# A change to a kernel

A Trainium2 kernel in raw Bass. Each change is traced through the code before it is run; then its result is given, and at the end why.

## The reference

~~~python
import jax, jax.numpy as jnp
from jax import lax
import numpy as np
D_MODEL = 1024
BATCH = 1
SEQ = 2048
DEPTH = 1
D_MIX = D_MODEL
D_POOL = D_MIX // 2
POOL_WINDOWS = (2, 4, 8, 16)
N_POOL_GROUPS = len(POOL_WINDOWS)
POOL_GROUP = D_POOL // N_POOL_GROUPS
D_CONV = D_MIX - D_POOL
CONV_WIDTH = 3
D_PROJ = D_POOL + 3 * D_CONV
N_EXPERTS = 16
N_EXPERT_GROUPS = 4
EXPERTS_PER_GROUP = N_EXPERTS // N_EXPERT_GROUPS
TOP_K = 2
D_EXPERT = D_MODEL // 2
EXPERT_BLOCK = 128
ALPHA = float((2 * DEPTH) ** 0.25)
BETA = float((8 * DEPTH) ** -0.25)
LN_EPS = 1e-5
kernel_name = "hybrid_pool_conv_grouped_moe_deepnorm"
def layer_norm(x, g, b):
    xf = x.astype(jnp.float32)
    mu = jnp.mean(xf, axis=-1, keepdims=True)
    xc = xf - mu
    var = jnp.mean(xc * xc, axis=-1, keepdims=True)
    return (xc * lax.rsqrt(var + LN_EPS) * g + b).astype(x.dtype)
def causal_multiscale_pool(v, pool_w, pool_scale):
    bsz, s, _ = v.shape
    vf = v.astype(jnp.float32)
    csum = jnp.cumsum(vf, axis=1)
    n_avail = jnp.arange(1, s + 1, dtype=jnp.float32)
    outs = []
    for g, win in enumerate(POOL_WINDOWS):
        sl = slice(g * POOL_GROUP, (g + 1) * POOL_GROUP)
        cg = csum[..., sl]
        prev = jnp.pad(cg, ((0, 0), (win, 0), (0, 0)))[:, :s]
        mean = (cg - prev) / jnp.minimum(n_avail, float(win))[None, :, None]
        outs.append(mean - vf[..., sl])
    pooled = jnp.stack(outs, axis=2).astype(v.dtype)
    mixed = jnp.einsum("bsgc,gcd->bsgd", pooled, pool_w).reshape(bsz, s, D_POOL)
    return mixed * pool_scale
def gated_short_conv(gate_b, gate_c, u, conv_w, conv_b):
    z = gate_c * u
    y = lax.conv_general_dilated(
        z, conv_w[:, None, :], window_strides=(1,), padding=[(CONV_WIDTH - 1, 0)],
        dimension_numbers=("NWC", "WIO", "NWC"), feature_group_count=D_CONV)
    return gate_b * (y + conv_b)
def hybrid_mixer(h, w_in, pool_w, pool_scale, conv_w, conv_b, w_out):
    proj = h @ w_in
    v = proj[..., :D_POOL]
    gb = proj[..., D_POOL:D_POOL + D_CONV]
    gc = proj[..., D_POOL + D_CONV:D_POOL + 2 * D_CONV]
    u = proj[..., D_POOL + 2 * D_CONV:]
    pool_out = causal_multiscale_pool(v, pool_w, pool_scale)
    conv_out = gated_short_conv(gb, gc, u, conv_w, conv_b)
    return jnp.concatenate([pool_out, conv_out], axis=-1) @ w_out
def grouped_moe(x, w_router, router_bias, w1, w3, w2):
    t, d = x.shape
    probs = jax.nn.softmax((x @ w_router).astype(jnp.float32), axis=-1)
    sel = probs + router_bias.astype(jnp.float32)
    grp_score = lax.top_k(sel.reshape(t, N_EXPERT_GROUPS, EXPERTS_PER_GROUP), 2)[0].sum(-1)
    gidx = jnp.argmax(grp_score, axis=-1)
    gmask = jnp.arange(N_EXPERT_GROUPS)[None, :] == gidx[:, None]
    emask = jnp.repeat(gmask, EXPERTS_PER_GROUP, axis=1)
    _, eidx = lax.top_k(jnp.where(emask, sel, -jnp.inf), TOP_K)
    gate = jnp.take_along_axis(probs, eidx, axis=-1)
    gate = gate / jnp.sum(gate, axis=-1, keepdims=True)
    m = t * TOP_K
    flat_e = eidx.reshape(m).astype(jnp.int32)
    flat_tok = jnp.arange(m, dtype=jnp.int32) // TOP_K
    order = jnp.argsort(flat_e, stable=True)
    e_sorted = flat_e[order]
    counts = jnp.bincount(flat_e, length=N_EXPERTS)
    starts = jnp.cumsum(counts) - counts
    padded = ((counts + EXPERT_BLOCK - 1) // EXPERT_BLOCK) * EXPERT_BLOCK
    pend = jnp.cumsum(padded)
    pstarts = pend - padded
    rank = jnp.arange(m, dtype=jnp.int32) - starts[e_sorted]
    dest_sorted = (pstarts[e_sorted] + rank).astype(jnp.int32)
    dest = jnp.zeros((m,), jnp.int32).at[order].set(dest_sorted)
    n_rows = ((m + EXPERT_BLOCK - 1) // EXPERT_BLOCK + N_EXPERTS) * EXPERT_BLOCK
    n_blocks = n_rows // EXPERT_BLOCK
    xbuf = jnp.zeros((n_rows, d), x.dtype).at[dest].set(x[flat_tok])
    blk_start = jnp.arange(n_blocks, dtype=jnp.int32) * EXPERT_BLOCK
    blk_e = jnp.minimum(jnp.searchsorted(pend, blk_start, side="right"), N_EXPERTS - 1)
    def expert_block(args):
        xb, e = args
        hid = jax.nn.silu(xb @ w1[e]) * (xb @ w3[e])
        return hid @ w2[e]
    ybuf = lax.map(expert_block, (xbuf.reshape(n_blocks, EXPERT_BLOCK, d), blk_e))
    ybuf = ybuf.reshape(n_rows, d)
    y = ybuf[dest].reshape(t, TOP_K, d) * gate[..., None].astype(x.dtype)
    return jnp.sum(y, axis=1)
def setup_inputs(seed: int = 0) -> dict:
    key = jax.random.key(seed)
    ks = jax.random.split(key, 20)
    f32 = jnp.float32
    nrm = lambda k, shape: jax.random.normal(k, shape, f32)
    return {
        "x": nrm(ks[0], (BATCH, SEQ, D_MODEL)),
        "ln_in_g": 1.0 + 0.02 * nrm(ks[1], (D_MODEL,)),
        "ln_in_b": 0.02 * nrm(ks[2], (D_MODEL,)),
        "w_in": nrm(ks[3], (DEPTH, D_MODEL, D_PROJ)) * D_MODEL ** -0.5,
        "pool_w": nrm(ks[4], (DEPTH, N_POOL_GROUPS, POOL_GROUP, POOL_GROUP)) * POOL_GROUP ** -0.5,
        "pool_scale": 1.0 + 0.1 * nrm(ks[5], (DEPTH, D_POOL)),
        "conv_w": nrm(ks[6], (DEPTH, CONV_WIDTH, D_CONV)) * CONV_WIDTH ** -0.5,
        "conv_b": 0.02 * nrm(ks[7], (DEPTH, D_CONV)),
        "w_out": nrm(ks[8], (DEPTH, D_MIX, D_MODEL)) * (D_MIX ** -0.5 * BETA),
        "ln1_g": 1.0 + 0.02 * nrm(ks[9], (DEPTH, D_MODEL)),
        "ln1_b": 0.02 * nrm(ks[10], (DEPTH, D_MODEL)),
        "w_router": nrm(ks[11], (D_MODEL, N_EXPERTS)) * D_MODEL ** -0.5,
        "router_bias": 0.01 * nrm(ks[12], (N_EXPERTS,)),
        "exp_w1": nrm(ks[13], (DEPTH, N_EXPERTS, D_MODEL, D_EXPERT)) * D_MODEL ** -0.5,
        "exp_w3": nrm(ks[14], (DEPTH, N_EXPERTS, D_MODEL, D_EXPERT)) * D_MODEL ** -0.5,
        "exp_w2": nrm(ks[15], (DEPTH, N_EXPERTS, D_EXPERT, D_MODEL)) * (D_EXPERT ** -0.5 * BETA),
        "ln2_g": 1.0 + 0.02 * nrm(ks[16], (DEPTH, D_MODEL)),
        "ln2_b": 0.02 * nrm(ks[17], (DEPTH, D_MODEL)),
    }
def reference(x, ln_in_g, ln_in_b, w_in, pool_w, pool_scale, conv_w, conv_b, w_out,
              ln1_g, ln1_b, w_router, router_bias, exp_w1, exp_w3, exp_w2, ln2_g, ln2_b):
    bsz, s, d = x.shape
    h = layer_norm(x, ln_in_g, ln_in_b)
    for l in range(DEPTH):
        mix = hybrid_mixer(h, w_in[l], pool_w[l], pool_scale[l], conv_w[l], conv_b[l], w_out[l])
        h = layer_norm(ALPHA * h + mix, ln1_g[l], ln1_b[l])
        ffn = grouped_moe(h.reshape(bsz * s, d), w_router, router_bias,
                          exp_w1[l], exp_w3[l], exp_w2[l]).reshape(bsz, s, d)
        h = layer_norm(ALPHA * h + ffn, ln2_g[l], ln2_b[l])
    return h
_drawn_inputs = setup_inputs
def setup_inputs(seed=0):
    import zlib
    import numpy as np
    out = dict(_drawn_inputs(seed))
    spreads = {}
    factors = {}
    for name, (base, spread) in spreads.items():
        noise = np.random.default_rng([zlib.crc32(name.encode()), seed]).standard_normal(out[name].shape)
        drawn = base * np.exp(spread * noise) if base else spread * noise
        out[name] = __import__('jax').numpy.asarray(drawn.astype(out[name].dtype))
    for name, factor in factors.items():
        out[name] = (out[name] * factor).astype(out[name].dtype)
    return out
~~~

## The kernel

This version passes the check below. Parts that the changes do not touch are left out, as marked.

~~~python
from contextlib import ExitStack
import numpy as np
import concourse.bass as bass
import concourse.mybir as mybir
F32 = mybir.dt.float32
F32R = mybir.dt.float32r
F16 = mybir.dt.float16
I32 = mybir.dt.int32
U32 = mybir.dt.uint32
ACT = mybir.ActivationFunctionType
ALU = mybir.AluOpType
AX = mybir.AxisListType
P = 128
SEQ = 2048
D = 1024
KT = D // P
CHUNK = 512
# ... lines 18 to 24 left out
NE = 16
NEG = 4
EPG = NE // NEG
DE = 512
FT = DE // P
# ... lines 30 to 35 left out
EU = 6
# ... lines 37 to 39 left out
CAP = SEQ // P
COLS = NE * CAP
NONE = float(SEQ)
ROW = D + NE
# ... lines 44 to 54 left out
    def link(self, ins):
        self.need(self.mark(ins))
def carry(eng, sem):
    eng.sem_inc(sem, 1)
def build(nc, x, ln_in_g, ln_in_b, w_in, pool_w, pool_scale, conv_w, conv_b, w_out, ln1_g, ln1_b,
          w_router, router_bias, exp_w1, exp_w3, exp_w2, ln2_g, ln2_b, out):
    h0_dram = nc.dram_tensor("h0_scratch", (SEQ, D), F32).ap()
    h1_dram = nc.dram_tensor("h1_scratch", (SEQ, ROW), F32).ap()
# ... lines 63 to 69 left out
    with ExitStack() as ctx:
# ... lines 71 to 74 left out
        def aligned(name, to):
            gap = (to - (nc.sbuf_base + 31) // 32 * 32) % PHASE
            if gap:
                sb(name, [P, gap // 4])
        ring_hi = sb("ring_hi", [P, RING, UNIT], F32R)
        ring_hi_end = nc.sbuf_base
        ring_at = ring_hi_end - 4 * RING * UNIT
        ring_lo = sb("ring_lo", [P, RING, UNIT], F32R)
        ring_lo_end = nc.sbuf_base
        stage = sb("stage", [P, 2, UNIT])
        ident = sb("ident", [P, P])
        iota_c = sb("iota_c", [P, COLS], F16)
        upper = sb("upper", [P, P], F16)
        ones = sb("ones", [P, P], F16)
        lists = sb("lists", [P, 2, COLS], F16)
        seen = sb("seen", [P, NE], F16)
        ids = sb("ids", [P, NT])
        bias_bc = sb("bias_bc", [P, NE])
        tri = sb("tri", [P, EPG, EPG])
        small = sb("small", [P, 64])
        small_at = nc.sbuf_base - 4 * 64
        stats = small[:, 0:12].rearrange("p (a b) -> p a b", a=2)
        mv, vareps, rstd, half = small[:, 12:14], small[:, 14:15], small[:, 15:16], small[:, 16:17]
        mv_1, vareps_1, rstd_1 = small[:, 28:30], small[:, 30:31], small[:, 31:32]
        gate_0, lack = small[:, 17:18], small[:, 18:19]
        gat_0 = nc.alloc_sbuf_tensor_at("gat_0", [P, 1], U32, offset=small_at + 4 * 24)
        ARENA = 15488
        aligned("arena_pad", ring_at)
        arena = sb("arena", [P, ARENA])
        arena_at = nc.sbuf_base - 4 * ARENA
        LOW = ARENA - (EU - 2) * UNIT
        class Place:
            def __init__(self, at=arena_at, end=arena_at + 4 * LOW):
                self.at, self.end = at, end
            def __call__(self, name, shape, dt=F32):
# ... lines 110 to 112 left out
                t = nc.alloc_sbuf_tensor_at(name, shape, dt, offset=self.at)
# ... lines 114 to 144 left out
        class Routing:
            def __init__(self, c, work, keep, rows, cols):
# ... lines 147 to 188 left out
        xg = lo_7("xg", [P, ROW])
        whole = lo_7("whole", [P, 2 * COLS], F16)
# ... lines 191 to 195 left out
        nblk = r("nblk", [P, NE])
# ... lines 197 to 229 left out
        by_col = e("by_col", [P, COLS, 3], U32)
# ... lines 231 to 233 left out
        gat_now = e("gat_now", [P, 1], U32)
# ... lines 235 to 246 left out
        acc = [ctx.enter_context(nc.psum_tensor(f"acc{i}", [P, 512], F32)) for i in range(4)]
        aux = ctx.enter_context(nc.psum_tensor("aux", [P, 512], F32))
        tp = [ctx.enter_context(nc.psum_tensor(f"tp{i}", [P, 4, P], F32)) for i in range(2)]
        logits = ctx.enter_context(nc.psum_tensor("logits", [P, 512], F32))
# ... lines 251 to 259 left out
        s_cset = sem("const_set")
        s_pw = sem("pool_w_split")
        s_stage = [sem(f"stage{j}_in") for j in range(EU)]
# ... lines 263 to 319 left out
        s_gn = sem("gather_index")
# ... lines 321 to 340 left out
        s_plist = sem("columns_ready")
# ... lines 342 to 357 left out
        def _(sp):
            def load_mixer(j):
                if j < 8:
                    s0 = 2 if j % 2 == 0 else 0
                    dst = stage[:, j % 2, :].rearrange("p (k s c) -> p k s c", k=KT, s=2)
                    for i in range(2):
                        sp.dma_start(dst[:, :, i], w_in_v[:, :, s0 + i, j // 2, :]).then_inc(s_stage[j % 2], 16)
                else:
                    n, b = divmod(j - 8, 2)
                    dst = stage[:, j % 2, :].rearrange("p (a r c) -> p a r c", a=2, r=2)
                    for i in range(2):
                        sp.dma_start(dst[:, i], w_out_v[:, b, n, i]).then_inc(s_stage[j % 2], 16)
# ... lines 370 to 385 left out
            def load_expert(ex, j):
                v = (w1_v, w3_v, w2_v)[j // 2]
                kts = v.shape[3] // 2
                src = v[ex // NEG, ex % NEG, :, (j % 2) * kts:(j % 2 + 1) * kts, :]
                dst = staged(j)[:, 0, :].rearrange("p (k c) -> p k c", k=kts)
                sp.dma_start(dst, src).then_inc(s_stage[j], 16)
# ... lines 392 to 401 left out
            for ex in range(1, NE):
                for j in range(EU):
# ... lines 404 to 408 left out
        def _(pe):
            def three(dst, w_hi, w_lo, x_hi, x_lo, start, stop):
                nc.tensor.matmul(dst, w_hi, x_hi, start=start, stop=False)
                nc.tensor.matmul(dst, w_hi, x_lo, start=False, stop=False)
                return nc.tensor.matmul(dst, w_lo, x_hi, start=False, stop=stop)
            def unit_cols(slot, lo, n):
                return [a[:, slot, lo:lo + n] for a in (ring_hi, ring_lo)]
            def section(slot, which, bank, cols=slice(0, CHUNK)):
                for k in range(KT):
                    w = unit_cols(slot, (2 * k + which) * P, P)
                    mm = three(acc[bank][:, cols], *w, ht_v[0][:, k, cols], ht_v[1][:, k, cols], k == 0, k == KT - 1)
                return mm
            def first_units():
                for h in range(2):
                    pe.wait_ge(s_trlo, 4 * h + 4)
                    for j in range(2):
                        pe.wait_ge(s_lo, j + 1)
                        for which in range(2):
                            mm = section(j, which, 2 * j + which, slice(h * 2 * P, (h + 1) * 2 * P))
                            if h == 1:
                                mm.then_inc(s_sec[2 * j + which], 1)
                            elif j == 1:
                                tr_tile(0, 2 + which)
            def transpose_tile(rows, sem_out, banks=tp):
                for b in range(2):
                    for q in range(4):
                        k = 4 * b + q
                        mm = nc.tensor.transpose(banks[b][:, q, :], rows[:, k * P:(k + 1) * P], ident[:])
                    mm.then_inc(sem_out, 1)
            def tr_tile(c, t):
                pe.wait_ge(s_h, c * TPC + t + 1)
                if not (isinstance(c, int) and c == 0 and t < 2):
                    pe.wait_ge(s_trlo, (c * TPC + (2 if c == 0 else t)) * 2)
                if t == 0 and c > 1:
                    pe.wait_ge(s_h1tc, (c - 1) * TPC * 2)
                transpose_tile(hres[:, t, :] if isinstance(c, int) and c == 0 else hrow[:, t % 2, :], s_tr,
                               first_banks[t] if isinstance(c, int) and c == 0 else tp)
            def pool_map(c, g):
                if isinstance(c, int) and c == 0 and g == 0:
# ... lines 448 to 450 left out
                if not (isinstance(c, int) and c == 0 and g == 0):
# ... lines 452 to 461 left out
            def route_tile(c, t):
                pe.wait_ge(s_h1tc, (c * TPC + t + 1) * 2)
                tile = (c * TPC + t)
                dst = logits[:, bass.ds(tile * NE, NE)]
                for k in range(KT):
                    mm = nc.tensor.matmul(dst, h1t[:, k, :], wr[:, k, :], start=(k == 0), stop=(k == KT - 1))
                mm.then_inc(s_log, 1)
# ... lines 469 to 471 left out
            def ranks(c, last=False):
# ... lines 473 to 483 left out
                mm = nc.tensor.matmul(before, upper[:], rm[:].rearrange("p t e -> p (t e)"), start=False, stop=True)
                if last:
                    nc.tensor.matmul(counts, ones[:], seen[:], start=True, stop=False)
                    for t in range(TPC):
                        mm = nc.tensor.matmul(counts, ones[:], rm[:, t, :], start=False, stop=t == TPC - 1)
                mm.then_inc(s_pre, 1)
# ... lines 490 to 493 left out
            def list_tiles(c):
                if c == LAST:
                    pe.wait_ge(s_xtlo, 2)
                for k in range(2):
                    pe.wait_ge(s_hot, 2 * c + k + 1)
                    for t in range(TPC):
                        mm = nc.tensor.matmul(aux[:, k * COLS:(k + 1) * COLS], rt[c].hot_r[:, k, t, :],
                                              rt[c].hot_c[:, k, t, :], start=t == 0, stop=t == TPC - 1)
                mm.then_inc(s_lst, 1)
            def chunk(c, first, last):
# ... lines 504 to 527 left out
                def half(j, t, n, b):
                    for a in range(2):
                        for q in range(2):
# ... lines 531 to 533 left out
                            mm = three(acc[t][:], *w, *xs, b == 0 and a == 0 and q == 0, b == 1 and a == 1 and q == 1)
                    if b == 1:
                        mm.then_inc(s_out, 1)
                    return mm
                for j in range(8, 10 if last else CU):
# ... lines 539 to 546 left out
                    for t in range(TPC):
# ... lines 548 to 551 left out
                        mm = half(j, t, n, b)
# ... lines 553 to 558 left out
                    if b == 0:
                        mm.then_inc(s_used, 1)
# ... lines 561 to 577 left out
            pe.wait_ge(s_cset, 1)
# ... lines 579 to 584 left out
            def h1_last(t):
# ... lines 586 to 590 left out
                for b in range(2):
                    for q in range(4):
                        k = 4 * b + q
                        mm = nc.tensor.transpose(last_banks[t % 2][b][:, q, :], hres[:, t, k * P:(k + 1) * P], ident[:])
                    mm.then_inc(s_h1t, 1)
            def route_last(t):
                pe.wait_ge(s_h1tc, (LAST * TPC + t + 1) * 2)
                tile = LAST * TPC + t
                for k in range(KT):
                    mm = nc.tensor.matmul(logits[:, tile * NE:(tile + 1) * NE], (h1t, h1t_b)[t % 2][:, k, :], wr[:, k, :],
                                          start=(k == 0), stop=(k == KT - 1))
                mm.then_inc(s_log, 1)
# ... lines 603 to 612 left out
            def up(e_of, which, used, xt=(xt_hi, xt_lo)):
                for h in range(2):
                    pe.wait_ge(s_elo[which], e_of * 2 + h + 1)
                    for q in range(4):
                        k = 4 * h + q
                        xs = unit_cols(2 * which + h, q * 512, 512)
                        mm = three(acc[which][:], xt[0][:, k, :], xt[1][:, k, :], *xs,
                                   k == 0, k == KT - 1)
                mm.then_inc(used, 1)
            def down(e_of, rows_of=None):
                for h in range(2):
# ... lines 624 to 626 left out
                    for q in range(2):
                        k = 2 * h + q
                        for n in range(2):
                            xs = unit_cols(4 + h, q * 1024 + n * 512, 512)
                            mm = three(acc[2 + n][:], ht_hi[:, k, :], ht_lo[:, k, :], *xs,
                                       k == 0, k == FT - 1)
                mm.then_inc(s_w2, 1)
            def down_last():
                for h in range(2):
                    pe.wait_ge(s_elo[2], (NE - 1) * 2 + h + 1)
                for n in range(2):
                    for k in range(FT):
                        xs = unit_cols(4 + k // 2, (k % 2) * 1024 + n * 512, 512)
                        mm = three(acc[2 + n][:], ht_hi[:, k, :], ht_lo[:, k, :], *xs, k == 0, k == FT - 1)
                    mm.then_inc((s_y0, s_w2)[n], 1)
            def hid_tile(b, bank=aux[:].rearrange("p (q t) -> p q t", t=P)):
# ... lines 643 to 645 left out
                for q in range(FT):
                    mm = nc.tensor.transpose(bank[:, q, :], hid[:, q * P:(q + 1) * P], ident[:])
                mm.then_inc(s_htr, 1)
# ... lines 649 to 662 left out
            pe.wait_ge(s_plist, 1)
# ... lines 664 to 683 left out
        def _(act):
# ... lines 685 to 727 left out
            def alpha_h1(c, t):
# ... lines 729 to 732 left out
                act.dma_start(sum_dram[bass.ds((c * TPC + t) * P, P), :], hres[:, t, :]).then_inc(s_ahout[t], 16)
            def res_load(c, t):
                act.wait_ge(s_ahout[t], c * 16)
                act.wait_ge(s_h0out[t], c * 16)
                act.dma_start(hres[:, t, :], h0_dram[bass.ds((c * TPC + t) * P, P), :]).then_inc(s_hres[t], 16)
# ... lines 738 to 839 left out
            def gate_col(b, e_of):
                act.wait_ge(s_gat, b * 16 + 16)
                nc.scalar.copy(gate[:, bass.ds(b, 1)], xg[:, bass.ds(e_of + D, 1)]).then_inc(s_gcol, 1)
# ... lines 843 to 897 left out
        def _(dve):
            ch = Chain(dve, s_dve)
            V = nc.vector
            def split_lo(slot_in, count, slot):
                dve.wait_ge(s_hi, count)
                hi, lo = (a[:, slot:slot + 1, :] for a in (ring_hi, ring_lo))
                V.tensor_tensor(lo, staged(slot_in), hi.bitcast(F32), ALU.subtract).then_inc(s_lo, 1)
# ... lines 905 to 909 left out
            def norm_stats(rows, mv=mv, vareps=vareps):
# ... lines 911 to 914 left out
                V.tensor_scalar(vareps[:], mv[:, 1:2], EPS, None, ALU.add).then_inc(s_ve, 1)
            def norm_rows(n, rows, g, b, done, mv=mv, rstd=rstd):
                ch.link(V.scalar_tensor_tensor(out=rows, in0=rows, scalar=mv[:, 0:1], in1=g, op0=ALU.subtract, op1=ALU.mult))
                dve.wait_ge(s_rstd, n + 1)
                V.scalar_tensor_tensor(out=rows, in0=rows, scalar=rstd[:], in1=b, op0=ALU.mult, op1=ALU.add).then_inc(done, 1)
            def ln_h(c, t, n):
                if isinstance(c, int) and c == 0:
                    rows = hres[:, t, :]
                    dve.wait_ge(s_x0[t], 16)
                else:
                    rows = hrow[:, t % 2, :]
# ... lines 926 to 928 left out
            def ln_h1(c, t, n):
                rows = hres[:, t, :]
# ... lines 931 to 940 left out
            def z_rows(c, g):
# ... lines 942 to 944 left out
                V.tensor_tensor(zext[:, 2:], zext[:, 2:], acc[0][:], ALU.mult).then_inc(s_z, 1)
                dve.wait_ge(s_z, c * NG + g + 1)
                V.tensor_copy(zhist[:, g, :], zext[:, CHUNK:]).then_inc(s_free[0], 1)
            def pool_rows(c, g):
# ... lines 949 to 956 left out
                src, k = vext, 1
# ... lines 958 to 961 left out
                for i in range(levels):
                    dst = bufs[i % 2]
                    lo = 2 * k - 1
                    ch.link(V.tensor_tensor(dst[:, lo:n], src[:, lo:n], src[:, lo - k:n - k], ALU.add))
                    src, k = dst, 2 * k
# ... lines 967 to 977 left out
            def pooled_split(c, g):
                dve.wait_ge(s_pohi, c * NG + g + 1)
                V.tensor_tensor(mix_v[1][:, g, :], sum_a[:, HIST:], mix_v[0][:, g, :].bitcast(F32),
                                ALU.subtract).then_inc(s_polo, 1)
            def gate_rows(c, g):
                dve.wait_ge(s_sec[3], c * NG + g + 1)
                V.tensor_tensor(cacc[:], cacc[:], acc[3][:], ALU.mult).then_inc(s_cv, 1)
            def conv_lo(c, g):
                dve.wait_ge(s_cvhi, c * NG + g + 1)
                V.tensor_tensor(mix_v[1][:, NG + g, :], cacc[:], mix_v[0][:, NG + g, :].bitcast(F32),
                                ALU.subtract).then_inc(s_mix, 1)
            def pool_mix_lo(c, g):
                dve.wait_ge(s_pmhi, c * NG + g + 1)
                V.scalar_tensor_tensor(out=mix_v[1][:, g, :], in0=aux[:], scalar=ps[:, g:g + 1],
                                       in1=mix_v[0][:, g, :].bitcast(F32), op0=ALU.mult,
                                       op1=ALU.subtract).then_inc(s_mix, 1)
            def residual(c, n, t):
# ... lines 995 to 1001 left out
                V.scalar_tensor_tensor(out=cols, in0=cols, scalar=ALPHA, in1=acc[t][:], op0=ALU.mult,
                                       op1=ALU.add).then_inc(s_res, 1)
            def first_expert_lo(j):
                dve.wait_ge(s_ehi[j // 2], j % 2 + 1)
                V.tensor_tensor(ring_lo[:, j:j + 1, :], staged(j), ring_hi[:, j:j + 1, :].bitcast(F32),
                                ALU.subtract).then_inc(s_elo[j // 2], 1)
# ... lines 1008 to 1038 left out
            def route_mask(c):
# ... lines 1040 to 1053 left out
                V.scalar_tensor_tensor(out=tgi(r.mask), in0=r.glost[:].unsqueeze(3).to_broadcast(G4), scalar=-1.0,
                                       in1=tgi(r.top), op0=ALU.is_lt, op1=ALU.mult).then_inc(s_mask, 1)
# ... lines 1056 to 1059 left out
                V.tensor_tensor(r.gates[:].rearrange("p t (i g) -> p t g i", g=NEG), tgi(r.prob),
                                r.gden[:].unsqueeze(2).unsqueeze(3).to_broadcast(G4), ALU.mult).then_inc(s_gates, 1)
# ... lines 1062 to 1084 left out
            def take_lists(c):
                dve.wait_ge(s_lst, c + 1)
                flat = lists[:].rearrange("p k c -> p (k c)")
                V.tensor_tensor(flat, flat, aux[:], ALU.add).then_inc(s_taken, 1)
            def first_index():
                dve.wait_ge(s_taken, NCH - 1)
                V.tensor_copy(gat_0[:], lists[:, 0, 0:1]).then_inc(s_gn, 1)
            def first_full():
# ... lines 1093 to 1095 left out
                V.scalar_tensor_tensor(out=seen[:, 0:1], in0=lack, scalar=0.0, in1=seen[:, 0:1], op0=ALU.max,
                                       op1=ALU.add).then_inc(s_room, 1)
            def chunk(c, first, last):
# ... lines 1099 to 1102 left out
                for j in range(CU):
# ... lines 1104 to 1119 left out
                    if first and j == 1:
                        dve.wait_ge(s_pw, 1)
                        V.tensor_tensor(pw_lo[:], pw_raw, pw_hi[:].bitcast(F32), ALU.subtract).then_inc(s_pw, 1)
# ... lines 1123 to 1161 left out
                    else:
# ... lines 1163 to 1169 left out
                        if j == 10:
                            first_expert_lo(1)
                            first_expert_lo(4)
# ... lines 1173 to 1179 left out
            def x_lo_0():
                for h in range(2):
                    dve.wait_ge(s_xthi, h + 1)
                    V.tensor_tensor(xt0_lo[:, 4 * h:4 * h + 4, :], x0_banks[h], xt0_hi[:, 4 * h:4 * h + 4, :].bitcast(F32),
                                    ALU.subtract).then_inc(s_xtlo, 1)
# ... lines 1185 to 1202 left out
            dve.wait_ge(s_cset, 2)
# ... lines 1204 to 1211 left out
            def x_lo(b):
                for h in range(2):
                    dve.wait_ge(s_xthi, b * 2 + h + 1)
                    V.tensor_tensor(xt_lo[:, 4 * h:4 * h + 4, :], tp[h][:], xt_hi[:, 4 * h:4 * h + 4, :].bitcast(F32),
                                    ALU.subtract).then_inc(s_xtlo, 1)
            def hid_rows(b):
                dve.wait_ge(s_silu, b + 1)
                dve.wait_ge(s_w3, b + 1)
                if not (isinstance(b, int) and b == 0):
                    dve.wait_ge(s_htr, b)
                dve.wait_ge(s_gcol, b + 1)
                col = gate_0 if isinstance(b, int) and b == 0 else gate[:, bass.ds(b, 1)]
                V.scalar_tensor_tensor(out=hid[:], in0=act_a[:], scalar=col, in1=acc[1][:], op0=ALU.mult,
                                       op1=ALU.mult).then_inc(s_hid, 1)
            def hid_lo(b):
                dve.wait_ge(s_hthi, b + 1)
                bank = hid_0[:] if isinstance(b, int) and b == 0 else aux[:].rearrange("p (k t) -> p k t", t=P)
                V.tensor_tensor(ht_lo[:], bank, ht_hi[:].bitcast(F32),
                                ALU.subtract).then_inc(s_htlo, 1)
            first_expert_lo(2)
            first_expert_lo(3)
            route_shift(NCH - 1)
            route_wins(NCH - 1)
            route_mask(NCH - 1)
            route_hots(NCH - 1, True)
            def tt(out, a, b, op):
                ch.link(V.tensor_tensor(out, a, b, op))
            hid_rows(0)
            dve.wait_ge(s_lst, NCH)
            V.tensor_tensor(gat_now[:], aux[:, 1:2], lists[:, 0, 1:2], ALU.add).then_inc(s_gn, 1)
            tt(whole[:], lists[:].rearrange("p k c -> p (k c)"), aux[:], ALU.add)
            hid_lo(0)
            V.tensor_tensor(by_col[:, :, 0], whole[:, 0:COLS], whole[:, COLS:], ALU.min)
            V.tensor_copy(by_col[:, :, 1], whole[:, 0:COLS])
            V.tensor_copy(by_col[:, :, 2], whole[:, COLS:]).then_inc(s_plist, 1)
            first_expert_lo(EU - 1)
            dve.wait_ge(s_tset, 2)
            tt(cnt[:].rearrange("p (i g) -> p g i", g=NEG),
               logits[:, NT * NE + TPC * NE:NT * NE + (TPC + 1) * NE].rearrange("p (g i) -> p g i", i=EPG),
               iota_e[:].rearrange("p (g i) -> p g i", i=EPG), ALU.subtract)
            tt(over[:], cnt[:].unsqueeze(2).to_broadcast([P, NE, NE]),
               iota_k[:].unsqueeze(1).to_broadcast([P, NE, NE]), ALU.is_gt)
            ch.link(red(nblk[:], over[:], ALU.add))
            ch.link(V.tensor_scalar(nblk[:], nblk[:], 1.0, None, ALU.max))
            ch.link(V.tensor_scalar(nblk[:, 0:1], nblk[:, 0:1], 2.0, None, ALU.max))
            ch.link(V.tensor_tensor_scan(end[:], row_1[:], nblk[:], 0.0, ALU.mult, ALU.add))
            x_lo(1)
            B3 = [P, NBP + 1, NE]
            tt(tb_a[:], end[:].unsqueeze(1).to_broadcast(B3), iota_b[:].unsqueeze(2).to_broadcast(B3), ALU.is_le)
            ch.link(red(f_e[:], tb_a[:], ALU.add))
            ch.link(V.tensor_scalar(f_e[:], f_e[:], float(NE - 1), None, ALU.min))
            ch.mark(V.tensor_copy(table[:, 0, :], f_e[:, 0:NBP]))
            tt(f_next[:], f_e[:, 0:NBP], f_e[:, 1:], ALU.not_equal)
            ch.mark(V.tensor_copy(table[:, 1, :], f_next[:]))
            ch.mark(V.tensor_scalar(f_same[:], f_next[:], -1.0, 1.0, ALU.mult, ALU.add))
            ch.link(V.tensor_scalar(f_step[:], f_e[:, 1:], float(CAP), -1.0, ALU.mult, ALU.add))
            tt(f_step[:], f_step[:], f_next[:], ALU.mult)
            ch.link(V.tensor_scalar(f_step[:], f_step[:], 1.0, None, ALU.add))
            ch.link(V.tensor_tensor_scan(f_col[:], f_same[:], f_step[:], 0.0, ALU.mult, ALU.add))
            ch.mark(V.tensor_scalar(table[:, 2, 1:NBP], f_col[:, 0:NBP - 1], float(COLS - 1), None, ALU.min))
            ch.mark(V.memset(table[:, 2, 0:1], 0))
            ch.mark(V.tensor_copy(nblocks[:, 0:1], end[:, NE - 1:NE]))
            ch.mark(V.tensor_scalar(nblocks[:, 1:2], end[:, NE - 1:NE], -1.0, None, ALU.add))
            ch.link(V.tensor_scalar(nblocks[:, 2:3], end[:, NE - 1:NE], -2.0, None, ALU.add))
            dve.sem_inc(s_tab, 1)
            def units_lo(ex, w):
                for h in range(2):
                    j = 2 * w + h
                    dve.wait_ge(s_ehi[w], ex * 2 + h + 1)
                    V.tensor_tensor(ring_lo[:, j:j + 1, :], staged(j), ring_hi[:, j:j + 1, :].bitcast(F32),
                                    ALU.subtract).then_inc(s_elo[w], 1)
            def final_sums(b):
                at0 = isinstance(b, int) and b == 0
# ... lines 1285 to 1289 left out
                for n in range(2):
                    cols = slice(n * 512, (n + 1) * 512)
                    ins = V.tensor_tensor(rrow[:, cols], srow[:, cols], acc[2 + n][:], ALU.add)
                ins.then_inc(s_y, 1)
            def final_rows(b):
                at0 = isinstance(b, int) and b == 0
# ... lines 1296 to 1305 left out
                V.tensor_scalar(fve[:], fmv[:, 1:2], EPS, None, ALU.add).then_inc(s_fve, 1)
# ... lines 1307 to 1310 left out
                V.scalar_tensor_tensor(out=nrow[:], in0=rrow[:], scalar=fmv[:, 0:1], in1=g_2[:],
                                       op0=ALU.subtract, op1=ALU.mult).then_inc(s_fm, 1)
            def final_last(b):
# ... lines 1314 to 1316 left out
                for n in range(2):
# ... lines 1318 to 1322 left out
                    V.tensor_tensor(rrow[:, cols], srow[:, cols], acc[2 + n][:], ALU.add).then_inc(s_fst, 1)
# ... lines 1324 to 1332 left out
                V.tensor_scalar(fve[:], fmv[:, 1:2], EPS, None, ALU.add).then_inc(s_fve, 1)
                dve.wait_ge(s_fn, b)
                V.scalar_tensor_tensor(out=nrow[:], in0=rrow[:], scalar=fmv[:, 0:1], in1=g_2[:],
                                       op0=ALU.subtract, op1=ALU.mult).then_inc(s_fm, 1)
# ... lines 1337 to 1339 left out
                V.scalar_tensor_tensor(out=arow[:], in0=nrow[:], scalar=frstd[:], in1=b_2[:],
                                       op0=ALU.mult, op1=ALU.add).then_inc(s_fo, 1)
            def turn(b, first, prev=None):
                e_of = dve.value_load(table[0:1, 0, bass.ds(b, 1)], min_val=0, max_val=NE - 1)
                ends = dve.value_load(table[0:1, 1, bass.ds(b, 1)], min_val=0, max_val=1)
                if not first:
                    ended = dve.value_load(table[0:1, 1, bass.ds(b - 1, 1)], min_val=0, max_val=1)
# ... lines 1347 to 1363 left out
            with dve.Fori(2, nb1) as b:
                turn(b, False)
            turn(nb1, False, dve.value_load(nblocks[0:1, 2:3], min_val=NE - 1, max_val=NB - 2))
            final_last(nb1)
        @block.gpsimd
        def _(pool):
            G = nc.gpsimd
            ch = Chain(pool, s_pool_c)
            ch.link(G.memset(half[:], -0.5))
            ch.link(G.memset(ident[:], 0.0))
            G.affine_select(out=ident[:], in_=ident[:], compare_op=ALU.not_equal, fill=1.0, base=0,
                            pattern=[[-1, P]], channel_multiplier=1).then_inc(s_cset, 1)
            G.memset(vhist[:], 0.0)
            G.memset(zhist[:], 0.0)
            G.iota(edge[:], pattern=[[0, NG], [1, HIST]], base=1, channel_multiplier=0,
                   allow_small_or_imprecise_dtypes=True).then_inc(s_cset, 1)
            def route_consts():
                ch.mark(G.iota(raw_i[:], pattern=[[1, COLS]], base=0, channel_multiplier=0,
                               allow_small_or_imprecise_dtypes=True))
                ch.mark(G.iota(raw_s[:].rearrange("p (g i) -> p g i", i=EPG), pattern=[[CAP, NEG], [CAP * NEG, EPG]],
                               base=0, channel_multiplier=0, allow_small_or_imprecise_dtypes=True))
                ch.mark(G.memset(raw_i2[:], 1.0))
                ch.link(G.memset(tri[:], 1.0))
                ch.link(G.affine_select(out=raw_i2[:], in_=raw_i2[:], compare_op=ALU.is_gt, fill=0.0, base=0,
                                        pattern=[[1, P]], channel_multiplier=-1))
# ... lines 1389 to 1391 left out
                G.affine_select(out=tri[:], in_=tri[:], compare_op=ALU.is_gt, fill=0.0, base=0,
                                pattern=[[-1, EPG], [1, EPG]], channel_multiplier=0).then_inc(s_kset, 1)
                G.memset(ones[:], 1.0).then_inc(s_kset, 1)
                G.memset(lists[:], NONE).then_inc(s_kset, 1)
                G.iota(ids[:], pattern=[[P, NT]], base=-SEQ, channel_multiplier=1,
                       allow_small_or_imprecise_dtypes=True).then_inc(s_kset, 1)
            def gates_out(c):
                pool.wait_ge(s_gates, c + 1)
                carry(pool, s_pool_past)
                rows = h1_dram[c * CHUNK:(c + 1) * CHUNK, D:ROW].rearrange("(t p) e -> p t e", p=P)
                pool.dma_start(rows, rt[c].gates[:]).then_inc(s_gout, 16)
# ... lines 1403 to 1405 left out
            def tile_rows(c, t):
                return bass.ds((c * TPC + t) * P, P)
# ... lines 1408 to 1412 left out
            def x_load(c, t):
# ... lines 1414 to 1416 left out
                elif not (isinstance(c, int) and c == 1):
# ... lines 1418 to 1421 left out
            def h1_norm(c, t, n):
# ... lines 1423 to 1425 left out
                pool.dma_start(h1_dram[tile_rows(c, t), 0:D], hres[:, t, :]).then_inc(s_h1out[t], 16)
# ... lines 1427 to 1462 left out
            pool.wait_ge(s_gn, 1)
            pool.wait_ge(s_zero, 1)
            carry(pool, s_pool_past)
            G.indirect_dma_start(xg_0[:], None, h1_dram[0:(NCH - 1) * CHUNK, :],
                                 bass.IndirectOffsetOnAxis(ap=gat_0[:, 0:1], axis=0),
# ... lines 1468 to 1471 left out
            G.iota(iota_e[:].rearrange("p (g i) -> p g i", i=EPG), pattern=[[P * CAP, NEG], [P * CAP * NEG, EPG]], base=0,
                   channel_multiplier=0, allow_small_or_imprecise_dtypes=True)
            G.iota(iota_k[:], pattern=[[P, NE]], base=0, channel_multiplier=0, allow_small_or_imprecise_dtypes=True)
            G.iota(iota_b[:], pattern=[[1, NBP + 1]], base=0, channel_multiplier=0,
                   allow_small_or_imprecise_dtypes=True).then_inc(s_tset, 1)
            G.memset(row_1[:], 1.0).then_inc(s_tset, 1)
            G.memset(xg[:], 0.0).then_inc(s_zero, 1)
            gates_out(NCH - 1)
            def index_sums(b):
                if not (isinstance(b, int) and b == 0):
                    pool.wait_ge(s_sgat, b * 16)
                pool.wait_ge(s_seq, b + 1)
                carry(pool, s_pool_past)
                G.tensor_copy(sum_now[:], by_blk[:, bass.ds(b, 1), 0]).then_inc(s_sn, 1)
            def gather_sums(b):
                pool.wait_ge(s_sn, b + 1)
                pool.wait_ge(s_y, b + 1)
                if not (isinstance(b, int) and b < 2):
                    pool.wait_ge(s_put, b * 16 - 16)
                carry(pool, s_pool_past)
                G.indirect_dma_start(srow[:], None, sum_dram, bass.IndirectOffsetOnAxis(ap=sum_now[:, 0:1], axis=0),
                                     bounds_check=SEQ - 1, oob_is_err=False).then_inc(s_sgat, 16)
            def index_put(b):
                if not (isinstance(b, int) and b == 0):
                    pool.wait_ge(s_put, b * 16)
                carry(pool, s_pool_past)
                G.tensor_copy(put_now[:], by_blk[:, bass.ds(b, 1), 1]).then_inc(s_pn, 1)
            def put_sums(b):
# ... lines 1500 to 1502 left out
                G.indirect_dma_start(sum_dram, bass.IndirectOffsetOnAxis(ap=put_now[:, 0:1], axis=0), rrow[:], None,
# ... lines 1504 to 1507 left out
            def final_put(b):
                if not (isinstance(b, int) and b == 0):
                    pool.wait_ge(s_store, b * 16)
                carry(pool, s_pool_past)
                G.tensor_copy(out_now[:], by_blk[:, bass.ds(b, 1), 2]).then_inc(s_on, 1)
                pool.wait_ge(s_fn, b + 1)
                G.tensor_tensor(orow[:], arow[:], b_2[:], ALU.add).then_inc(s_fo, 1)
                pool.wait_ge(s_on, b + 1)
                pool.wait_ge(s_fo, b + 2)
                carry(pool, s_pool_past)
                G.indirect_dma_start(out_rows, bass.IndirectOffsetOnAxis(ap=out_now[:, 0:1], axis=0), orow[:], None,
                                     bounds_check=SEQ - 1, oob_is_err=False).then_inc(s_store, 16)
            def index_rows(b):
                col = pool.value_load(table[0:1, 2, bass.ds(b, 1)], min_val=0, max_val=COLS - 1)
                G.tensor_copy(by_blk[:, bass.ds(b, 1), :], by_col[:, bass.ds(col, 1), :]).then_inc(s_seq, 1)
                if not (isinstance(b, int) and b < 2):
                    pool.wait_ge(s_gat, b * 16)
                    carry(pool, s_pool_past)
                    G.tensor_copy(gat_now[:], by_col[:, bass.ds(col, 1), 0]).then_inc(s_gn, 1)
            def gather_rows(b):
                if not (isinstance(b, int) and b == 1):
                    pool.wait_ge(s_xt, b * 2)
                    pool.wait_ge(s_gcol, b)
                pool.wait_ge(s_gn, b + 1)
                carry(pool, s_pool_past)
                G.indirect_dma_start(xg[:], None, h1_dram, bass.IndirectOffsetOnAxis(ap=gat_now[:, 0:1], axis=0),
                                     bounds_check=SEQ - 1, oob_is_err=False).then_inc(s_gat, 16)
            def block_end(b, rows, sums):
                index_put(b)
                if sums:
                    index_sums(b + 1)
                if rows:
                    index_rows(b + 3)
                if rows:
                    gather_rows(b + 3)
                put_sums(b)
# ... lines 1544 to 1547 left out
            def last_end(b):
# ... lines 1549 to 1551 left out
                G.tensor_copy(out_now[:], by_blk[:, bass.ds(b, 1), 2]).then_inc(s_on, 1)
# ... lines 1553 to 1555 left out
                G.indirect_dma_start(out_rows, bass.IndirectOffsetOnAxis(ap=out_now[:, 0:1], axis=0), arow[:], None,
                                     bounds_check=SEQ - 1, oob_is_err=False).then_inc(s_store, 16)
            pool.sem_inc(s_y, 1)
            pool.sem_inc(s_fo, 1)
            for t in range(TPC):
                pool.wait_ge(s_h1out[t], 16 * NCH)
            pool.wait_ge(s_gout, 16 * NCH)
            pool.wait_ge(s_zero, 2)
            gather_rows(1)
            for t in range(TPC):
                pool.wait_ge(s_ahout[t], 16 * NCH)
            G.memset(srow[:], 0.0).then_inc(s_szero, 1)
            pool.wait_ge(s_plist, 1)
            pool.wait_ge(s_tab, 1)
            nb = pool.value_load(nblocks[0:1, 0:1], min_val=NE + 1, max_val=NB)
            index_rows(0)
            index_rows(1)
            index_rows(2)
            gather_rows(2)
            index_sums(0)
            pool.wait_ge(s_szero, 1)
            gather_sums(0)
            nb1 = pool.value_load(nblocks[0:1, 1:2], min_val=NE, max_val=NB - 1)
            nb2 = pool.value_load(nblocks[0:1, 2:3], min_val=NE - 1, max_val=NB - 2)
            block_end(0, True, True)
            with pool.Fori(1, nb2) as b:
                block_end(b, True, True)
            block_end(nb2, False, True)
            last_end(nb1)
            pool.wait_ge(s_gat, nb * 16 + 16)
# ... lines 1586 to 1602 left out
~~~

## The check

Each version is built for the chip and then run in the instruction-level simulator with its race detector on. The run must end, and the outputs must be finite and agree with the reference within bounds. A version can fail by a data race, a semaphore race, a deadlock, NaN or inf, wrong values, a read of memory that it has not written, or a refusal by the build. The simulator fills memory that was never written with NaN and refuses most reads of bytes that still belong to an earlier tile. The race detector takes semaphore waits and drains, with what follows from them, as order. Queue order serves between TensorE's matmuls and transposes, except in the row-tile case below; on another engine it does not order a compute instruction's write after an earlier compute instruction's read, whatever the distance. It also counts as data races, when nothing orders them, two engines on one PSUM bank and 32-partition quadrant, reads included; two matmuls from different row tiles of one tiling mode into one bank and quadrant; and two Pool instructions in which different Q7 cores both read or both write the same 16 partitions, the cores being counted from each operand's start partition. A wait on an engine's compute instruction covers its earlier compute instructions. Most reads of SBUF or PSUM bytes last written under another tensor's name are refused, padding included.

## Change 1, to the kernel above

~~~diff
--- before.py
+++ after.py
@@ -85,6 +85,7 @@
         ident = sb("ident", [P, P])
         iota_c = sb("iota_c", [P, COLS], F16)
         upper = sb("upper", [P, P], F16)
+        upper16 = nc.alloc_sbuf_tensor_at("upper16", [P, P], mybir.dt.float16, offset=nc.sbuf_base-256)
         ones = sb("ones", [P, P], F16)
         lists = sb("lists", [P, 2, COLS], F16)
         seen = sb("seen", [P, NE], F16)
@@ -430,10 +431,14 @@
                             elif j == 1:
                                 tr_tile(0, 2 + which)
             def transpose_tile(rows, sem_out, banks=tp):
+                H = mybir.dt.float16
                 for b in range(2):
                     for q in range(4):
                         k = 4 * b + q
-                        mm = nc.tensor.transpose(banks[b][:, q, :], rows[:, k * P:(k + 1) * P], ident[:])
+                        dst = banks[b][:, q, :].bitcast(H)
+                        src = rows[:, k * P:(k + 1) * P].bitcast(H).rearrange("p (c h) -> p c h", h=2)
+                        for h in range(2):
+                            mm = nc.tensor.transpose(dst[:, h * P:(h + 1) * P], src[:, :, h], upper16[:])
                     mm.then_inc(sem_out, 1)
             def tr_tile(c, t):
                 pe.wait_ge(s_h, c * TPC + t + 1)
@@ -1371,8 +1376,9 @@
             ch = Chain(pool, s_pool_c)
             ch.link(G.memset(half[:], -0.5))
             ch.link(G.memset(ident[:], 0.0))
-            G.affine_select(out=ident[:], in_=ident[:], compare_op=ALU.not_equal, fill=1.0, base=0,
-                            pattern=[[-1, P]], channel_multiplier=1).then_inc(s_cset, 1)
+            ch.link(G.affine_select(out=ident[:], in_=ident[:], compare_op=ALU.not_equal, fill=1.0, base=0,
+                            pattern=[[-1, P]], channel_multiplier=1))
+            G.tensor_copy(upper16[:], ident[:]).then_inc(s_cset, 1)
             G.memset(vhist[:], 0.0)
             G.memset(zhist[:], 0.0)
             G.iota(edge[:], pattern=[[0, NG], [1, HIST]], base=1, channel_multiplier=0,
~~~

### Trace

1. The diff, in order.
 - Hunk 1 adds `upper16`, fp16 [128,128], at `nc.sbuf_base-256`, just after `upper`. A row is 128*2 = 256 bytes, so it covers `upper`.
 - Hunk 2 replaces each fp32 transpose in `transpose_tile` by two fp16 ones, with `upper16` as identity. PSUM banks `tp` or `first_banks[t]` are written through a bitcast.
 - Hunk 3 links the `affine_select` and adds a Pool `tensor_copy` into `upper16`, which now carries the first `s_cset` increment.

2. Does the new allocation cost space or hit a neighbour? `upper` is [P, P] F16, exactly 256 bytes and a multiple of 32, so the offset is its start. `ones` begins after it. No space is added, and the alias with `upper` is exact.

3. Is the identity complete before PE reads it? Pool does memset, link, `affine_select`, link, then the copy with `s_cset` +1. PE has `pe.wait_ge(s_cset, 1)`, so the copy is covered. The later `iota(edge)` still brings the count to 2 for DVE's `dve.wait_ge(s_cset, 2)`. The wait on the copy also covers the earlier `ident` write, which still serves the other transposes. The values 0 and 1 are exact in fp16. The counts close.

4. Are the operands legal? Input, identity and output are all fp16. The Trainium skill's PSUM page says that a transpose writes the input dtype uncast. Each output is 128 fp16 elements at half-word offset 0 or 128 of a 512-byte slot, so unit step, even length and 4-byte start hold, and each element lands at its own address. The source steps by 2 halves within one partition, starting at byte 0 or 2, which is element-aligned. Nothing is refused on these grounds.

5. Does clearing of written bits harm the second transpose? Such a transpose clears the bank's bits and overwrites, leaving other data alone. Nothing accumulates in these slots. For each k, h=0 fills bytes 0 to 255 and h=1 fills bytes 256 to 511. `mm.then_inc` remains once per b on the last of eight transposes. The semaphore counts are unchanged, and PE matmuls complete in order.

6. Do the bytes in a slot form the fp32 transpose? Take b=0, q=0, k=0 and output partition c. `src[:, :, 0]` is the low half of `rows[r, c]`, and `src[:, :, 1]` the high half. The destination holds L0, L1, ..., L127 in halves 0 to 127, then H0, ..., H127 in halves 128 to 255. An fp32 reader needs L0,H0,L1,H1 and so on. Instead word 0 is (L0, L1), word 1 is (L2, L3), and word 63 is (L126, L127). Word 64 is (H0, H1), and word 127 is (H126, H127). A middle slot q=2 has the same arrangement at byte 1024, and the last, b=1 q=3, the same at 1536.

7. Could a consumer reinterleave the halves? `tp` is declared `[P, 4, P], F32`, and the later `x_lo` shows the plain fp32 form of such reads. The mixer consumers that fill `ht_v[0]` and `ht_v[1]` are in left-out lines, but the diff changes none of them, and they passed with fp32 transposes. `section` indexes `ht_v[0][:, k, cols]` by token, which the planar arrangement contradicts.

8. What values result? In words 0 to 63 the upper half is L1, L3, ..., low mantissa bits of normalised rows. These are nearly uniform, so the eight exponent bits are all ones in about 1 of 256 words. One tile has 1024*64 = 65536 such words, giving about 256 NaN or infinite patterns. Others have magnitudes near 1e38, which overflow in products. This follows on the first tile. The high-half words 64 to 127 look like ordinary numbers but are wrong. NaN therefore reaches the fp32 reads of the bank that fill `ht_v` in chunk 0.

9. What of the alias? `ranks` reads `upper[:]` as a triangular matrix, so Pool must write it after the identity. `route_consts` builds `raw_i2`, and the write itself is presumably in lines 1389 to 1391, left out; its call site is left out too. `tr_tile` for later chunks still reads `upper16`. Those reads would meet bytes written as `upper`, and no printed wait orders that Pool write after PE's reads. This is a second fault, a race or a refused read. Whether it comes before the first tile's NaN depends on that unseen call. Moving the constants early would make it first.

10. Forecast: no pass. The planar halves are certain on every schedule from the first transposed tile, and produce non-finite fp32 words at once. The overwritten identity is the rival, either as a race or as a foreign-name read. NaN or inf is ranked first.

Verdict before the run: it produces NaN or inf (chance of passing: 2 in 100).

### Result

The version produced NaN or inf.

~~~text
NonfiniteError: tp0 has 129 nan elements, 0.19683837890625%
~~~

## Why change 1 failed

Another version passed the same check. Against the failing version (the hunks that bear on the fault; 6 others are left out):

~~~diff
--- before.py
+++ after.py
@@ -85,7 +85,6 @@
         ident = sb("ident", [P, P])
         iota_c = sb("iota_c", [P, COLS], F16)
         upper = sb("upper", [P, P], F16)
-        upper16 = nc.alloc_sbuf_tensor_at("upper16", [P, P], mybir.dt.float16, offset=nc.sbuf_base-256)
         ones = sb("ones", [P, P], F16)
         lists = sb("lists", [P, 2, COLS], F16)
         seen = sb("seen", [P, NE], F16)
@@ -431,14 +432,10 @@
                             elif j == 1:
                                 tr_tile(0, 2 + which)
             def transpose_tile(rows, sem_out, banks=tp):
-                H = mybir.dt.float16
                 for b in range(2):
                     for q in range(4):
                         k = 4 * b + q
-                        dst = banks[b][:, q, :].bitcast(H)
-                        src = rows[:, k * P:(k + 1) * P].bitcast(H).rearrange("p (c h) -> p c h", h=2)
-                        for h in range(2):
-                            mm = nc.tensor.transpose(dst[:, h * P:(h + 1) * P], src[:, :, h], upper16[:])
+                        mm = nc.tensor.transpose(banks[b][:, q, :], rows[:, k * P:(k + 1) * P], ident[:])
                     mm.then_inc(sem_out, 1)
             def tr_tile(c, t):
                 pe.wait_ge(s_h, c * TPC + t + 1)
@@ -1376,9 +1377,8 @@
             ch = Chain(pool, s_pool_c)
             ch.link(G.memset(half[:], -0.5))
             ch.link(G.memset(ident[:], 0.0))
-            ch.link(G.affine_select(out=ident[:], in_=ident[:], compare_op=ALU.not_equal, fill=1.0, base=0,
-                            pattern=[[-1, P]], channel_multiplier=1))
-            G.tensor_copy(upper16[:], ident[:]).then_inc(s_cset, 1)
+            G.affine_select(out=ident[:], in_=ident[:], compare_op=ALU.not_equal, fill=1.0, base=0,
+                            pattern=[[-1, P]], channel_multiplier=1).then_inc(s_cset, 1)
             G.memset(vhist[:], 0.0)
             G.memset(zhist[:], 0.0)
             G.iota(edge[:], pattern=[[0, NG], [1, HIST]], base=1, channel_multiplier=0,
~~~

`transpose_tile` splits every fp32 into its two 16-bit halves and transposes each plane. It stores them side by side: `dst[:, h * P:(h + 1) * P]` puts all low halves in halfwords 0 to 127 of a slot and all high halves in 128 to 255. Read as fp32, words 0 to 63 are pairs of low halves (L0, L1), (L2, L3), and so on. The exponent field then comes from low mantissa bits of the rows, and is all ones in about 1 of 256 words.

`tp0` has 128 * 4 * 128 = 65536 fp32 elements, of which 32768 are such pairs. That predicts about 128; the message has 129, or 0.1968%. The message does not say which tile or access exposed it.

The repair restores `transpose(banks[b][:, q, :], rows[:, k * P:(k + 1) * P], ident[:])` and drops `upper16` with its copy. This cures the layout rather than hiding the NaN.

The rule comes from the code's fp32 view of the bank, with the Trainium skill's PSUM page: a 2-byte transpose with unit step, even runs and a 4-byte start puts each element at its own address, and transposes write the input dtype uncast. A chip would therefore hold the same misplaced halves and be harmed (not run).

The trace in hindsight. The forecast was right, and step 6 decided it. Step 8's 65536 pair words and 256 bad patterns are for a whole tile over two banks; one bank has 32768 and 128, which the 129 in `tp0` confirms. The result settles that the NaN was what the run reported, and that no fault of the `upper` alias was reported; the left-out `first_banks` leaves open whether `tp0` held the first tile. Step 9's doubt stays open: it rests on the left-out write of `upper` and the left-out call of `route_consts`. The passing version has no `upper16`, so that risk is gone there. Step 7 rests partly on left-out mixer consumers.

To carry over. When an fp32 transpose is replaced by two 16-bit ones through bitcasts, write out which halfwords form each destination word: low and high halves must interleave again before any fp32 read.
